# A change to a kernel

A Trainium2 kernel in raw Bass. Each change is traced through the code before it is run; then its result is given, and at the end why.

## The inputs

From the reference program:

~~~python
D_MODEL = 1024
BATCH = 1
SEQ = 1024
DEPTH = 1
MEM_LEN = 256
ROPE_THETA = 10000.0
MAX_POS_OFFSET = 1024
RET_HEADS = 4
RET_DK = 64
RET_DV = 64
RET_CHUNK = 128
RET_W = RET_HEADS * RET_DV
SGU_GROUPS = 4
SGU_DIM = 64
SGU_CHUNK = 128
SGU_W = SGU_GROUPS * SGU_DIM
MLA_HEADS = 8
MLA_Q_RANK = 256
MLA_KV_RANK = 128
MLA_NOPE = 64
MLA_ROPE = 32
MLA_V = 64
MLA_W = MLA_HEADS * MLA_V
ATTN_BLOCK = 128
D_MIX = RET_W + SGU_W + MLA_W
IN_COLS = 4 * RET_W + 2 * SGU_W + MLA_Q_RANK + MLA_KV_RANK + MLA_ROPE
XA_HEADS = 4
XA_DIM = 128
XA_W = XA_HEADS * XA_DIM
N_EXPERTS = 16
N_GROUPS = 4
EXPERTS_PER_GROUP = N_EXPERTS // N_GROUPS
TOP_K = 2
D_EXPERT = 256
DEEPNORM_ALPHA = (2 * DEPTH) ** 0.25
DEEPNORM_BETA = (8 * DEPTH) ** -0.25
LN_EPS = 1e-5
kernel_name = 'hybrid_retention_sgu_mla_moe'
~~~

The reference program's inputs, by name, type and shape:

~~~text
x: float32 [1, 1024, 1024]
mem: float32 [1, 256, 1024]
positions: int32 [1, 1024]
w_in: float32 [1, 1024, 1952]
w_out: float32 [1, 1024, 1024]
sgu_ln_g: float32 [1, 256]
sgu_ln_b: float32 [1, 256]
sgu_w: float32 [1, 4, 128, 128]
sgu_b: float32 [1, 4, 128]
mla_q_norm_g: float32 [1, 256]
mla_w_uq: float32 [1, 256, 768]
mla_kv_norm_g: float32 [1, 128]
mla_w_ukv: float32 [1, 128, 1024]
xa_wq: float32 [1, 1024, 512]
xa_wk: float32 [1, 1024, 512]
xa_wv: float32 [1, 1024, 512]
xa_wo: float32 [1, 512, 1024]
ln_mix_g: float32 [1, 1024]
ln_mix_b: float32 [1, 1024]
ln_xa_g: float32 [1, 1024]
ln_xa_b: float32 [1, 1024]
ln_moe_g: float32 [1, 1024]
ln_moe_b: float32 [1, 1024]
router_w: float32 [1024, 16]
router_bias: float32 [16]
expert_w_gate: float32 [1, 16, 1024, 256]
expert_w_up: float32 [1, 16, 1024, 256]
expert_w_down: float32 [1, 16, 256, 1024]
~~~

## The kernel

This version passes the check below. Parts that the changes do not touch are left out, as marked.

~~~python
import math
import concourse.bass as bass
import numpy as np
from concourse import mybir
f32 = mybir.dt.float32
f32r = mybir.dt.float32r
i32 = mybir.dt.int32
bf16 = mybir.dt.bfloat16
ACT = mybir.ActivationFunctionType
ALU = mybir.AluOpType
AX = mybir.AxisListType
P = 128
S, D = 1024, 1024
NT = S // P
KD = D // P
MEM = 256
RH, RD = 4, 64
RW = RH * RD
SG, SD = 4, 64
SW = SG * SD
MH, NOPE, ROPE, MV = 8, 64, 32, 64
MQ = NOPE + ROPE
QR, KVR = 256, 128
MW = MH * MV
XH, XD = 4, 128
XW = XH * XD
NE, NG, EG, DE = 16, 4, 4, 256
CAP = 192
SLOTS = NE * CAP
NOWHERE = 65535
RUN = [g * EG + e for e in range(EG) for g in range(NG)]
EPS = 1e-5
ALPHA = 2.0 ** 0.25
MLA_SCALE = MQ ** -0.5
XA_SCALE = XD ** -0.5
NEG = -1.0e30
CH_QK, CH_VG, CH_UV, CH_LAT = range(4)
CHUNK_W = [2 * RW, 2 * RW, 2 * SW, QR + KVR + ROPE]
CHUNK_AT = [0, 2 * RW, 4 * RW, 4 * RW + 2 * SW]
IN_COLS = sum(CHUNK_W)
C_ID, C_MASK, C_DEC, C_QDEC, C_INNER, C_ST, C_FREQ, C_TRI = 0, 128, 256, 768, 1024, 1280, 1282, 1346
C_COLS = 1474
NF = 64
SBUF_BASE = 16640
def constants():
    c = np.zeros((P, C_COLS), np.float64)
    r = np.arange(P)
    lg = np.log1p(-(2.0 ** (-5.0 - np.arange(RH))))
    c[:, C_ID:C_ID + P] = np.eye(P)
    c[:, C_MASK:C_MASK + P] = np.where(r[None, :] <= r[:, None], 0.0, NEG)
    for h in range(RH):
        diff = r[None, :] - r[:, None]
        dec = np.where(diff >= 0, np.exp(lg[h] * np.maximum(diff, 0)), 0.0) * RD ** -0.5
        c[:, C_DEC + P * h:C_DEC + P * (h + 1)] = dec
        c[:, C_INNER + RD * h:C_INNER + RD * (h + 1)] = (np.exp(lg[h] * (P - 1 - r)) * RD ** -0.5)[:, None]
        rows = slice(RD * (h % 2), RD * (h % 2) + RD)
        c[rows, C_QDEC + P * (h // 2):C_QDEC + P * (h // 2) + P] = np.exp(lg[h] * (r + 1))[None, :]
        c[rows, C_ST + h // 2] = np.exp(lg[h] * P)
    fr, fm = ((10000.0 ** (-np.arange(0, d, 2, dtype=np.float32) / np.float32(d)).astype(np.float64))
              .astype(np.float32) for d in (RD, ROPE))
    c[:, C_FREQ:C_FREQ + NF] = np.concatenate([fr, fm, fm])[None, :]
    c[:, C_TRI:C_TRI + P] = (r[:, None] <= r[None, :])
    return c.astype(np.float32)
class Shared:
    pass
def placer(nc):
    def at(name, kib, shape, dt=f32):
        return nc.alloc_sbuf_tensor_at(name, shape, dt, offset=SBUF_BASE + int(kib * 1024))
    return at
def over(ap, shape):
    return ap.broadcast_to(shape)
def project(nc, k):
    at, A = k.at, k.dram
    RAWX, RAWW = 4, 8
    xhi = at("xhi", 73, [P, KD, S], f32r)
    xlo = at("xlo", 105, [P, KD, S], f32r)
    whi = at("whi", 137, [P, KD, 512], f32r)
    wlo = at("wlo", 153, [P, KD, 512], f32r)
    xraw = at("xraw", 169, [P, RAWX, S])
    wraw = at("wraw", 185, [P, RAWW, 512])
    ta = at("rope_a", 201, [P, 512])
    tb = at("rope_b", 203, [P, 512])
    ang = at("ang", 12, [P, NT, NF])
    turns = at("turns", 14, [P, NT, NF])
    posi = at("posi", 205, [P, NT], i32)
    posf = at("posf", 205.125, [P, NT])
    ssq = at("ssq", 205.25, [P, NT, 2])
    stat = at("stat", 205.5, [P, 6])
    mv = at("mv", 205.625, [P, 2])
    rs = at("rs", 205.75, [P, 2])
    halfs = at("halfs", 205.875, [P, 2])
    junk = at("junk", 205.9375, [P, 256])
    gsg = at("sgu_g", 10, [P, SW])
    bsg = at("sgu_bb", 11, [P, SW])
    x_loaded = [k.sem(f"x_loaded{i}") for i in range(RAWX)]
    w_loaded = [k.sem(f"w_loaded{i}") for i in range(RAWW)]
    small_loaded = k.sem("small_loaded")
    norm_loaded = k.sem("norm_loaded")
    x_hi_done = k.sem("x_hi_done")
    x_lo_done = k.sem("x_lo_done")
    w_hi_done = k.sem("w_hi_done")
    w_lo_done = k.sem("w_lo_done")
    w_slice_used = k.sem("w_slice_used")
    unit_summed = k.sem("unit_summed")
    unit_taken = k.sem("unit_taken")
    act_part = k.sem("act_part")
    dve_chain = k.sem("dve_chain")
    var_ready = k.sem("var_ready")
    rstd_ready = k.sem("rstd_ready")
    pool_chain = k.sem("pool_chain")
    angles = k.sem("angles")
    tables = k.sem("tables")
    with nc.psum_tensor("unit_ps", [P, 4, 512], f32) as ps, \
            nc.Block() as block:
        units = [(c, t) for c in (CH_QK, CH_LAT, CH_UV, CH_VG) for t in range(NT)]
        order = [CH_QK, CH_LAT, CH_UV, CH_VG]
        BANKS = 4
        def slice_free(eng, c, s):
            if c and s < KD - 1:
                eng.wait_ge(w_slice_used, (c - 1) * (KD - 1) + s + 1)
            elif c:
                eng.wait_ge(unit_summed, c * NT)
        def next_slices(u, split_w):
            c = u // NT
            if u % NT == NT - 1 and c < 3:
                for s in range(KD - 1):
                    split_w(c + 1, s)
            elif c and u % NT == 0:
                split_w(c, KD - 1)
        @block.sync
        def _(sp):
            for c in range(4):
                for s in range(KD):
                    n = c * KD + s
                    if c == 0:
                        if s >= RAWX:
                            sp.wait_ge(x_lo_done, s - RAWX + 1)
                        sp.dma_start(xraw[:, s % RAWX, :], A["xT"][s]).then_inc(x_loaded[s % RAWX], 16)
                    if n >= RAWW:
                        sp.wait_ge(w_lo_done, n - RAWW + 1)
                    w = CHUNK_W[order[c]]
                    o = CHUNK_AT[order[c]]
                    sp.dma_start(wraw[:, s, 0:w], A["w_in"][s * P:(s + 1) * P, o:o + w]).then_inc(w_loaded[s], 16)
                    if n == 2:
                        sp.dma_start(k.cst[:], A["cst"]).then_inc(small_loaded, 16)
                        sp.dma_start(posi[:], A["positions"]).then_inc(small_loaded, 16)
                if c == 0:
                    sp.dma_start(gsg[:], over(A["sgu_ln_g"], [P, SW])).then_inc(norm_loaded, 16)
                    sp.dma_start(bsg[:], over(A["sgu_ln_b"], [P, SW])).then_inc(norm_loaded, 16)
            sp.wait_ge(w_lo_done, 4 * KD)
            sp.dma_start(k.gq[:], A["q_norm_g"]).then_inc(k.up_loaded, 16)
            sp.dma_start(k.gkv[:], A["kv_norm_g"]).then_inc(k.up_loaded, 16)
            sp.dma_start(k.sgb[:], A["sgu_bT"]).then_inc(k.up_loaded, 16)
            sp.dma_start(k.wuq[:], A["w_uq"].rearrange("(k p) n -> p k n", p=P)).then_inc(k.up_loaded, 16)
            sp.dma_start(k.wukv[:], A["w_ukv"]).then_inc(k.up_loaded, 16)
            sp.dma_start(k.wsg[:], A["sgu_wT"]).then_inc(k.up_loaded, 16)
        @block.scalar
        def _(act):
            def split_w(c, s):
                n = c * KD + s
                w = CHUNK_W[order[c]]
                act.wait_ge(w_loaded[s], 16 * (c + 1))
                slice_free(act, c, s)
                act.activation(whi[:, s, 0:w], wraw[:, s, 0:w], ACT.Copy).then_inc(w_hi_done, 1)
            for s in range(KD):
                act.wait_ge(x_loaded[s % RAWX], 16 * (s // RAWX + 1))
                act.activation(xhi[:, s, :], xraw[:, s % RAWX, :], ACT.Copy).then_inc(x_hi_done, 1)
                split_w(0, s)
                if s == KD - 1:
                    act.wait_ge(angles, 1)
                    act.activation(k.sin[:], ang[:], ACT.Sin).then_inc(tables, 1)
                    act.wait_ge(angles, 2)
                    act.activation(k.cos[:], turns[:], ACT.Sin).then_inc(tables, 1)
            n_part = 0
            for u, (c, t) in enumerate(units):
                b = u % BANKS
                next_slices(u, split_w)
                act.wait_ge(unit_summed, u + 1)
                if c == CH_VG:
                    act.activation(k.rv[:, t, :], ps[:, b, 0:RW], ACT.Copy).then_inc(act_part, 1)
                    if t >= 2:
                        act.wait_ge(unit_taken, u - 1)
                    act.activation(xraw[:, t % 2, 0:RW], ps[:, b, RW:2 * RW], ACT.Tanh, scale=0.5).then_inc(act_part, 1)
                elif c == CH_UV:
                    act.activation(k.su[:, t, :], ps[:, b, 0:SW], ACT.Copy).then_inc(act_part, 1)
                elif c == CH_LAT:
                    if t:
                        act.wait_ge(act_part, 2 * t)
                    act.activation(junk[:, 0:QR], ps[:, b, 0:QR], ACT.Square, accum_out=ssq[:, t, 0:1]).then_inc(act_part, 1)
                    act.wait_ge(act_part, 2 * t + 1)
                    act.activation(junk[:, 0:KVR], ps[:, b, QR:QR + KVR], ACT.Square, accum_out=ssq[:, t, 1:2]).then_inc(act_part, 1)
        @block.tensor
        def _(pe):
            def part(u, s):
                c, t = units[u]
                ci, b, w = u // NT, u % BANKS, CHUNK_W[c]
                if ci == 0 and t == 0:
                    pe.wait_ge(x_lo_done, s + 1)
                if t == 0:
                    pe.wait_ge(w_lo_done, ci * KD + s + 1)
                hi, lo = xhi[:, s, t * P:(t + 1) * P], xlo[:, s, t * P:(t + 1) * P]
                o = ps[:, b, 0:w]
                pe.matmul(o, hi, whi[:, s, 0:w], start=(s == 0), stop=False)
                pe.matmul(o, hi, wlo[:, s, 0:w], start=False, stop=False)
                last = pe.matmul(o, lo, whi[:, s, 0:w], start=False, stop=(s == KD - 1))
                if s == KD - 1:
                    last.then_inc(unit_summed, 1)
                elif t == NT - 1:
                    last.then_inc(w_slice_used, 1)
            for s in range(KD):
                for u in range(BANKS):
                    part(u, s)
            for u in range(BANKS, len(units)):
                pe.wait_ge(unit_taken, u - BANKS + 1)
                for s in range(KD):
                    part(u, s)
        @block.vector
        def _(dve):
            chain = [0]
            def link(ins):
                chain[0] += 1
                ins.then_inc(dve_chain, 1)
                dve.wait_ge(dve_chain, chain[0])
            def split_w(c, s):
                n = c * KD + s
                w = CHUNK_W[order[c]]
                dve.wait_ge(w_hi_done, n + 1)
                dve.tensor_tensor(wlo[:, s, 0:w], wraw[:, s, 0:w], whi[:, s, 0:w].bitcast(f32), ALU.subtract)\
                   .then_inc(w_lo_done, 1)
# ... lines 230 to 250 left out
            def prepare_weights():
                dve.wait_ge(k.up_loaded, 96)
                for s in range(2):
                    last = dve.tensor_scalar(k.wuq[:, s, :], k.wuq[:, s, :], k.gq[:, s:s + 1], None, ALU.mult)
                last.then_inc(k.up_ready, 1)
                dve.tensor_scalar(k.wukv[:], k.wukv[:], k.gkv[:, 0:1], None, ALU.mult).then_inc(k.up_ready, 1)
                dve.tensor_tensor(k.wsg[:], k.wsg[:], over(k.cst[:, None, C_TRI:C_TRI + P], [P, SG, P]), ALU.mult)\
                   .then_inc(k.up_ready, 1)
# ... lines 259 to 310 left out
            def link(ins):
                chain[0] += 1
                ins.then_inc(pool_chain, 1)
                pool.wait_ge(pool_chain, chain[0])
# ... lines 315 to 327 left out
def prepare(nc, k):
# ... lines 329 to 346 left out
    HD = 4 * MQ
# ... lines 348 to 374 left out
    with nc.psum_tensor("banks2", [P, 8, 512], f32) as ps, \
# ... lines 376 to 378 left out
            def latents_T(t):
                if t:
                    pe.wait_ge(kr_copied, t)
                pe.transpose(ps[:, 0, 0:P], k.cq[:, t, 0:P], ident)
                pe.transpose(ps[:, 0, P:2 * P], k.cq[:, t, P:2 * P], ident)
                pe.transpose(ps[:, 0, 2 * P:3 * P], k.ckv[:, t, :], ident)
                pe.transpose(ps[0:ROPE, 0, 3 * P:4 * P], k.kr[:, t, :], ident).then_inc(lat_t, 1)
            def ret_T(t):
                if t:
                    pe.wait_ge(qk_copied, t)
                for j in range(4):
                    last = pe.transpose(ps[:, 1, j * P:(j + 1) * P], k.qk[:, t, j * P:(j + 1) * P], ident)
                last.then_inc(qk_t, 1)
# ... lines 392 to 451 left out
            def copy_latents(t):
                act.wait_ge(lat_t, t + 1)
                act.activation(lat[:, t % 2, :], ps[:, 0, 0:QR + KVR], ACT.Copy).then_inc(lat_copied, 1)
                act.wait_ge(qk_t, t + 1)
                if t >= 2:
                    act.wait_ge(qd_made, t - 1)
                act.activation(qkt[:, t % 2, :], ps[:, 1, :], ACT.Copy).then_inc(qk_copied, 1)
# ... lines 459 to 482 left out
            def link(ins):
                chain[0] += 1
                ins.then_inc(dve_chain, 1)
                dve.wait_ge(dve_chain, chain[0])
# ... lines 487 to 542 left out
            def link(ins):
                chain[0] += 1
                ins.then_inc(pool_chain, 1)
                pool.wait_ge(pool_chain, chain[0])
# ... lines 547 to 557 left out
def attend(nc, k):
# ... lines 559 to 577 left out
    with nc.psum_tensor("s_ps", [P, 2, 2, 512], f32) as sps, \
            nc.psum_tensor("t_ps", [P, 2, 512], f32) as tps, \
            nc.psum_tensor("o_ps", [P, 2, 512], f32) as ops, \
            nc.Block() as block:
        @block.sync
        def _(sp):
            for s in range(KD):
                sp.dma_start(k.w_out_raw[:, s, :], A["w_out"][s * P:(s + 1) * P, :]).then_inc(k.w_out_loaded, 16)
            sp.wait_ge(zeroed, 2)
            for t in range(SLOTS // P):
                sp.dma_start(k.xs_dram[t * P:(t + 1) * P, :], zeros[:]).then_inc(k.rows_zeroed, 16)
                sp.dma_start(k.z_dram[t * P:(t + 1) * P, :], zeros[:]).then_inc(k.rows_zeroed, 16)
            sp.dma_start(k.info_dram.rearrange("(p r) c -> p (r c)", p=P), no_info[:]).then_inc(k.rows_zeroed, 16)
        def parts(u):
            i, h = units[u]
            return [(h, 0, i + 1), (h + 1, 0, i + 1)] if i < 4 else [(h, 0, 4), (h, 4, i + 1)]
        @block.tensor
        def _(pe):
            def scores(u):
                i = units[u][0]
                if u >= 2:
                    pe.wait_ge(exps, 2 * (u - 1))
                for j, (h, a, z) in enumerate(parts(u)):
                    last = pe.matmul(sps[:, u % 2, j, 0:(z - a) * P], k.qT[0:MQ, h, i * P:(i + 1) * P], k.kT[0:MQ, h, a * P:z * P],
                                     start=True, stop=True)
                last.then_inc(scored, 1)
            def turn(u):
                pe.wait_ge(exps, 2 * (u + 1))
                for j, (h, a, z) in enumerate(parts(u)):
                    if u:
                        pe.wait_ge(pT_copied if j == 0 else pT_copied_act, u)
                    for m in range(z - a):
                        last = pe.transpose(tps[:, j, m * P:(m + 1) * P], prob[:, u % 2, j, m * P:(m + 1) * P], ident)
                    last.then_inc(p_t, 1)
# ... lines 612 to 656 left out
            def link(ins):
                chain[0] += 1
                ins.then_inc(dve_chain, 1)
                dve.wait_ge(dve_chain, chain[0])
            def take(i):
                dve.wait_ge(pv_done, units.index((i + 1, 0)) if i + 1 < NT else len(units))
                link(dve.reciprocal(rinv[:, i, :], rsum[:, i, :]))
                dve.tensor_tensor(k.mixB[:, i, :].rearrange("p (h d) -> p h d", d=MV),
                                  ops[:, i % 2, :].rearrange("p (h d) -> p h d", d=MV),
                                  over(rinv[:, i, :, None], [P, MH, MV]), ALU.mult).then_inc(o_taken, 1)
# ... lines 667 to 690 left out
        def _(pool):
            pool.memset(zeros[:], 0.0).then_inc(zeroed, 1)
            pool.memset(no_info[:].bitcast(i32), NOWHERE).then_inc(zeroed, 1)
def mix_out(nc, k):
    at, A, cst = k.at, k.dram, k.cst
# ... lines 696 to 719 left out
    with nc.psum_tensor("mixT_ps", [P, 2, 2, 512], f32) as tps, \
            nc.psum_tensor("mix_acc", [P, 2, 2, 512], f32) as acc, \
# ... lines 722 to 738 left out
            def turn(t):
                if t >= 2:
                    pe.wait_ge(m_lo, t - 1)
                for j in range(KD):
                    src = k.mixA if j < 4 else k.mixB
                    last = pe.transpose(tps[:, t % 2, j // 4, (j % 4) * P:(j % 4 + 1) * P],
                                        src[:, t, (j % 4) * P:(j % 4 + 1) * P], ident)
                last.then_inc(mix_t, 1)
# ... lines 747 to 789 left out
            def link(ins):
                chain[0] += 1
                ins.then_inc(dve_chain, 1)
                dve.wait_ge(dve_chain, chain[0])
            def rest(t):
                dve.wait_ge(m_hi, t + 1)
                dve.tensor_tensor(mlo[:, t % 2].rearrange("p s c -> p (s c)"), tps[:, t % 2].rearrange("p j c -> p (j c)"),
                                  mhi[:, t % 2].rearrange("p s c -> p (s c)").bitcast(f32), ALU.subtract).then_inc(m_lo, 1)
            def norm(t):
                dve.wait_ge(rstd_ready, t + 1)
                link(dve.scalar_tensor_tensor(tmp[:], x1[:, t, :], mv[:, t % 2, 0:1], g[:], ALU.subtract, ALU.mult))
                link(dve.scalar_tensor_tensor(x1[:, t, :], tmp[:], rs[:, t % 2:t % 2 + 1], b[:], ALU.mult, ALU.add))
# ... lines 802 to 829 left out
            def link(ins):
                chain[0] += 1
                ins.then_inc(pool_chain, 1)
                pool.wait_ge(pool_chain, chain[0])
# ... lines 834 to 838 left out
def cross_attend(nc, k):
# ... lines 840 to 890 left out
    info_made = k.info_made
    info_i = k.info[:].bitcast(i32)
    weights_made, ov_made, ov_sum, consts_made = k.sem("weights_made"), k.sem("over_made"), k.sem("over_summed"), k.sem("consts6")
    ident = cst[:, C_ID:C_ID + P]
    x1 = k.x1
# ... lines 896 to 906 left out
    BATCHES = [(0, 4), (4, 6), (6, 8)]
    with nc.psum_tensor("x_tps", [P, 2, 512], f32) as tps, nc.psum_tensor("x_qps", [P, 512], f32) as qps, \
            nc.psum_tensor("x_sps", [P, 2, 512], f32) as sps, nc.psum_tensor("x_ops", [P, 512], f32) as ops, \
            nc.psum_tensor("x_acc", [P, 2, 512], f32) as acc, nc.Block(no_gpsimd_drain=True) as block:
# ... lines 911 to 926 left out
        def _(pe):
            def turn(t):
                if t >= 2:
                    pe.wait_ge(pT_taken, t - 1)
                if t >= 4:
                    pe.wait_ge(x2_copied, t - 3)
                for j in range(KD):
                    last = pe.transpose(tps[:, j // 4, (j % 4) * P:(j % 4 + 1) * P], x1[:, t, j * P:(j + 1) * P], ident)
                last.then_inc(x_t, 1)
# ... lines 936 to 946 left out
            def turn_queries(t):
                pe.wait_ge(q_taken, t + 1)
                for h in range(XH):
                    last = pe.transpose(qps[:, h * P:(h + 1) * P], qtok[:, h * P:(h + 1) * P], ident)
                last.then_inc(q_t, 1)
            def scores(t):
                pe.wait_ge(qT_taken, t + 1)
                if t:
                    pe.wait_ge(exps, XH * t)
                for h in range(XH):
                    last = pe.matmul(sps[:, h // 2, (h % 2) * MEM:(h % 2 + 1) * MEM], qT[:, h, :], k.xkT[:, h, :], start=True, stop=True)
                last.then_inc(scored, 1)
            def turn_probs(t):
                pe.wait_ge(scaled, t + 1)
                pe.wait_ge(x_lo, t + 2 if t + 1 < NT else NT)
                for j in range(2 * XH):
                    last = pe.transpose(tps[:, j // 4, (j % 4) * P:(j % 4 + 1) * P],
                                        prob[:, j // 2, (j % 2) * P:(j % 2 + 1) * P], ident)
                last.then_inc(p_t, 1)
# ... lines 966 to 976 left out
            def turn_x2(t):
                pe.wait_ge(x2_made, t + 1)
                if t > NT - 3:
                    pe.wait_ge(x2_copied, t)
                pe.wait_ge(pT_taken, min(NT, t + 3))
                for j in range(KD):
                    last = pe.transpose(tps[:, j // 4, (j % 4) * P:(j % 4 + 1) * P], x1[:, t, j * P:(j + 1) * P], ident)
                last.then_inc(x2_t, 1)
# ... lines 985 to 994 left out
            def place(n):
                lo, hi = BATCHES[n]
                pe.wait_ge(chosen, n + 1)
                if n == 0:
                    pe.wait_ge(consts_made, 3)
                    pe.wait_ge(exps, XH * NT)
                o = sps[:, n % 2, 0:NE * (hi - lo)]
# ... lines 1002 to 1021 left out
            def memory_values(m):
                for s in range(KD):
                    last = pe.matmul(acc[:, m, :], k.memT[:, s, m * P:(m + 1) * P], k.wv[:, s, :], start=(s == 0), stop=(s == KD - 1))
                last.then_inc(v_sum, 1)
# ... lines 1026 to 1059 left out
            def x_high(t):
                act.wait_ge(x_t, t + 1)
                if t:
                    act.wait_ge(q_sum, t)
                act.activation(xhi[:].rearrange(flat), tps[:].rearrange(flat), ACT.Copy).then_inc(x_hi, 1)
            def copy_x2(t):
                act.wait_ge(x2_t, t + 1)
                if t:
                    act.wait_ge(logit, t)
                act.activation(x2T[:].rearrange("p s c -> p (s c)"), tps[:].rearrange(flat), ACT.Copy).then_inc(x2_copied, 1)
            def negated(t):
                act.wait_ge(logit, t + 1)
                act.activation(neg_exp[:, t, :], qps[:, 0:NE], ACT.Exp, scale=-1.0).then_inc(neg_done, 1)
# ... lines 1073 to 1111 left out
        def _(dve):
            chain = [0]
            def link(ins):
                chain[0] += 1
                ins.then_inc(dve_chain, 1)
                dve.wait_ge(dve_chain, chain[0])
            def x_rest(t):
                dve.wait_ge(x_hi, t + 1)
                dve.tensor_tensor(xlo[:].rearrange(flat), tps[:].rearrange(flat), xhi[:].rearrange(flat).bitcast(f32), ALU.subtract)\
                   .then_inc(x_lo, 1)
            def residual(t):
                dve.wait_ge(summed, t + 1)
                dve.scalar_tensor_tensor(x1[:, t, :], x1[:, t, :], ALPHA, acc[:].rearrange(flat), ALU.mult, ALU.add).then_inc(taken, 1)
                dve.wait_ge(taken, t + 1)
                for j in range(2):
                    last = dve.bn_stats(st[:, j, :], x1[:, t, 512 * j:512 * j + 512])
                link(last)
                dve.bn_aggr(mv[:, t % 2, :], st[:].rearrange(flat)).then_inc(var_ready, 1)
            def norm(t):
                if t == 0:
                    dve.wait_ge(loaded, 48)
                dve.wait_ge(rstd_ready, t + 1)
                link(dve.scalar_tensor_tensor(tmp[:], x1[:, t, :], mv[:, t % 2, 0:1], g[:], ALU.subtract, ALU.mult))
                dve.scalar_tensor_tensor(x1[:, t, :], tmp[:], rs[:, t % 2:t % 2 + 1], b[:], ALU.mult, ALU.add).then_inc(x2_made, 1)
                dve.wait_ge(x2_made, t + 1)
            def rank_of(out, b, v):
                n = v.shape[1]
                for j in range(4):
                    if j < 3:
                        last = dve.tensor_tensor(b[:, j, :, j + 1:4], over(v[:, :, j:j + 1], [P, n, 3 - j]), v[:, :, j + 1:4], ALU.is_ge)
                    if j:
                        last = dve.tensor_tensor(b[:, j, :, 0:j], over(v[:, :, j:j + 1], [P, n, j]), v[:, :, 0:j], ALU.is_gt)
                link(last)
                link(dve.tensor_reduce(out, b.rearrange("p j n i -> p n i j"), AX.X, ALU.add))
# ... lines 1146 to 1153 left out
                r = rank[:, t].rearrange("p t g e -> p (t g) e")
                p = picked[:, t].rearrange("p t g e -> p (t g) e")
                rank_of(r, beats[:, :, NG * lo:NG * hi, :], v)
                link(dve.tensor_scalar(r, r, 2.0, None, ALU.is_lt))
                link(dve.tensor_tensor(p, r, v, ALU.mult))
                link(dve.tensor_reduce(gsum[:, t, :].rearrange("p t g -> p (t g)"), p, AX.X, ALU.add))
            def choose(n):
                lo, hi = BATCHES[n]
                t = slice(lo, hi)
                rank_of(best[:, t, :], gbeats[:, :, t, :], gsum[:, t, :])
                link(dve.tensor_scalar(best[:, t, :], best[:, t, :], 1.0, None, ALU.is_lt))
                link(dve.tensor_tensor(sel[:, t, :].rearrange("p t (g e) -> p (t g) e", e=EG), rank[:, t].rearrange("p t g e -> p (t g) e"),
                                       over(best[:, t, :].rearrange("p t g -> p (t g)")[:, :, None], [P, NG * (hi - lo), EG]), ALU.mult))
                dve.tensor_copy(sel_b[:, t, :], sel[:, t, :]).then_inc(chosen, 1)
                link(dve.tensor_tensor(gate[:, t, :], sel[:, t, :], score[:, t, :], ALU.mult))
                link(dve.tensor_reduce(den[:, t], gate[:, t, :], AX.X, ALU.add))
                link(dve.tensor_scalar(den[:, t], den[:, t], ALPHA, None, ALU.mult))
                link(dve.reciprocal(den[:, t], den[:, t]))
                dve.tensor_tensor(comb[:, t, :], gate[:, t, :], over(den[:, t][:, :, None], [P, hi - lo, NE]), ALU.mult)\
                   .then_inc(weights_made, 1)
            def number(n):
                lo, hi = BATCHES[n]
                t = slice(lo, hi)
                dve.wait_ge(placed, n + 1)
                at_row = sps[:, n % 2, 0:NE * (hi - lo)].rearrange("p (t e) -> p t e", e=NE)
                dve.scalar_tensor_tensor(fits[:, t, :], at_row, float(CAP) + 0.5, sel[:, t, :], ALU.is_lt, ALU.mult)
                link(dve.tensor_tensor(val[:, t, :], at_row, over(base[:].rearrange("p g e -> p (g e)")[:, None, :], [P, hi - lo, NE]), ALU.add))
                link(dve.tensor_tensor(val[:, t, :], val[:, t, :], fits[:, t, :], ALU.mult))
                dve.tensor_reduce(code[:, t, 0], val[:, t, :], AX.X, ALU.max)
                link(dve.tensor_reduce(code[:, t, 1], val[:, t, :], AX.X, ALU.add))
                link(dve.tensor_tensor(code[:, t, 1], code[:, t, 1], code[:, t, 0], ALU.subtract))
                link(dve.tensor_scalar(none[:, t, :], code[:, t, :], 0.5, float(NOWHERE + 1), ALU.is_lt, ALU.mult))
                dve.scalar_tensor_tensor(k.slot[:, t, :], code[:, t, :], -1.0, none[:, t, :], ALU.add, ALU.add).then_inc(slots_made, 1)
            def describe(n):
                lo, hi = BATCHES[n]
                t = slice(lo, hi)
                dve.wait_ge(slots_made, n + 1)
                dve.wait_ge(weights_made, n + 1)
                if n == 0:
                    dve.wait_ge(consts_made, 5)
                shape = [P, hi - lo, 2, NE]
                link(dve.tensor_tensor(of_slot[:, t], over(val[:, t, None, :], shape), over(code[:, t, :, None], shape), ALU.is_equal))
                link(dve.tensor_tensor(of_slot[:, t], of_slot[:, t], over(comb[:, t, None, :], shape), ALU.mult))
                dve.tensor_reduce(k.info[:, t, :, 0], of_slot[:, t], AX.X, ALU.add).then_inc(info_made, 1)
                dve.tensor_copy(info_i[:, t, 0, 1], k.slot[:, t, 1]).then_inc(info_made, 1)
            def take_values(m):
                dve.wait_ge(v_sum, m + 1)
                dve.tensor_copy(k.xv[:, m, :], acc[:, m, :]).then_inc(v_taken, 1)
            x_rest(0)
            take_values(0)
            for t in range(NT + 1):
                if t:
                    dve.wait_ge(o_hi, t)
                    dve.tensor_tensor(olo[:].rearrange(flat), ops[:], ohi[:].rearrange(flat).bitcast(f32), ALU.subtract)\
                       .then_inc(o_lo, 1)
                if t < NT:
                    dve.wait_ge(scored, t + 1)
                    for j in range(2):
                        last = dve.tensor_reduce(nmx[:, 2 * j:2 * j + 2], sps[:, j, :].rearrange("p (h m) -> p h m", m=MEM), AX.X, ALU.max, negate=True)
                    last.then_inc(maxed, 1)
                if t == NT:
                    choose(0)
                if t + 1 < NT:
                    x_rest(t + 1)
                if t < NT:
                    dve.wait_ge(exps, XH * (t + 1))
                    link(dve.reciprocal(rinv[:], rsum[:]))
                    dve.tensor_tensor(prob[:], prob[:], over(rinv[:, :, None], [P, XH, MEM]), ALU.mult).then_inc(scaled, 1)
                if t >= 2:
                    norm(t - 2)
                if t == 0:
                    take_values(1)
                    dve.memset(beats[:], 0.0)
                    link(dve.memset(gbeats[:], 0.0))
                    for s in range(XH):
                        dve.wait_ge(w_hi, s + 1)
                        dve.tensor_tensor(k.xwo_lo[:, s, :], rawo[:, s, :], k.xwo_hi[:, s, :].bitcast(f32), ALU.subtract).then_inc(w_lo, 1)
                if t == NT:
                    number(0)
                if t:
                    residual(t - 1)
                if t == NT - 1:
                    rank_experts(0)
            norm(NT - 1)
            rank_experts(1)
            choose(1)
            rank_experts(2)
            number(1)
            choose(2)
            number(2)
            for n in range(3):
                describe(n)
            dve.wait_ge(slots_made, 3)
            link(dve.tensor_tensor(over_cap[:], sel[:], fits[:], ALU.subtract))
            link(dve.tensor_reduce(den[:, 0:1], over_cap[:], AX.XY, ALU.add))
            dve.tensor_copy(ovsum[:], den[:, 0:1]).then_inc(ov_made, 1)
            dve.wait_ge(weights_made, 3)
            dve.tensor_tensor(k.comb_over[:].rearrange("p t (e g) -> p t g e", g=NG), over_cap[:].rearrange("p t (g e) -> p t g e", e=EG),
                              comb[:].rearrange("p t (g e) -> p t g e", e=EG), ALU.mult)
            dve.wait_ge(ov_sum, 1)
            link(dve.tensor_copy(k.over_flag[:], ops[0:1, 0:1]))
        @block.gpsimd
        def _(pool):
            chain = [0]
            def link(ins):
                chain[0] += 1
                ins.then_inc(pool_chain, 1)
                pool.wait_ge(pool_chain, chain[0])
            def scatter(n):
                pool.wait_ge(slots_made, n + 1)
                if n == 0:
                    pool.wait_ge(k.rows_zeroed, 16 * (2 * (SLOTS // P) + 1))
                for t in range(*BATCHES[n]):
                    pool.wait_ge(x2_made, t + 1)
                    for j in range(2):
                        pool.indirect_dma_start(k.xs_dram, bass.IndirectOffsetOnAxis(ap=k.slot[:, t, j:j + 1], axis=0), x1[:, t, :], None,
                                                bounds_check=SLOTS - 1, oob_is_err=False)\
                            .then_inc(k.rows_scattered, 16)
            imprecise = dict(allow_small_or_imprecise_dtypes=True)
            pool.memset(ones[:], 1.0).then_inc(consts_made, 1)
            pool.tensor_copy(tri[:], cst[:, C_TRI:C_TRI + P]).then_inc(consts_made, 1)
            pool.iota(base[:], [[CAP, NG], [NG * CAP, EG]], base=0, channel_multiplier=0, **imprecise).then_inc(consts_made, 1)
            pool.memset(info_i, NOWHERE).then_inc(consts_made, 1)
            pool.wait_ge(consts_made, 4)
            pool.iota(info_i[:, :, 0, 2], [[P, NT]], base=0, channel_multiplier=1).then_inc(consts_made, 1)
            link(pool.memset(half[:], -0.5))
            for t in range(NT):
                pool.wait_ge(var_ready, t + 1)
                link(pool.tensor_scalar(mv[:, t % 2, 1:2], mv[:, t % 2, 1:2], EPS, None, ALU.add))
                pool.tensor_tensor(rs[:, t % 2:t % 2 + 1], mv[:, t % 2, 1:2], half[:], ALU.pow).then_inc(rstd_ready, 1)
            for n in range(3):
                scatter(n)
def experts(nc, k):
    at, A, cst = k.at, k.dram, k.cst
    B1 = CAP - P
    ROWS = (P, B1)
    dn_hi = at("e_dn_hi", 12, [P, 2, 4, 512], f32r)
    dn_lo = at("e_dn_lo", 28, [P, 2, 4, 512], f32r)
    rows = [[at(f"x_rows{b}{c}", 44 + 8 * c + 4 * b, [ROWS[c], D]) for c in range(2)] for b in range(2)]
    z = [at(f"z{c}", 60 + 4 * c, [ROWS[c], D]) for c in range(2)]
    tmp = [at(f"ln3_tmp{c}", 68 + 4 * c, [ROWS[c], D]) for c in range(2)]
    o = [at(f"ln3_out{c}", 76 + 4 * c, [ROWS[c], D]) for c in range(2)]
    junk = at("ln3_junk", 84, [P, D])
    g, b_ = k.g3, k.b3
    gate_up, dn_raw = k.e_gu, k.e_dn
    xT = at("xgT", 137, [P, KD, CAP])
    hh = at("h", 143, [P, 2, CAP])
    act_g = at("silu_g", 144.5, [P, 2, CAP])
    hhi = at("h_hi", 146, [P, 2, CAP], f32r)
    hlo = at("h_lo", 147.5, [P, 2, CAP], f32r)
    info = at("slot_info", 149, [P, NE, 2, 4])
    wgt = at("slot_weight", 149.5, [P, 2, 2])
    ids = at("slot_ids", 149.53125, [P, 2, 2, 2], i32)
    zsum = at("z_sums", 149.5625, [P, 2, 2])
    nmean = at("z_neg_mean", 149.59375, [P, 2])
    sq = at("z_squares", 149.625, [P, 2])
    rs = at("z_rstd", 149.65625, [P, 2])
    half = at("minus_half", 149.6875, [P, 2])
    share = at("minus_share", 149.71875, [P, 1])
    ident = cst[:, C_ID:C_ID + P]
    info_i = info[:].bitcast(i32)
    gu_loaded, dn_loaded = k.gu_loaded, k.dn_loaded
    rows_loaded = [k.sem("rows_loaded_even"), k.sem("rows_loaded_odd")]
    info_loaded, consts_made, weight_read, ids_read = k.sem("info_loaded"), k.sem("consts7"), k.sem("weight_read"), k.sem("ids_read")
    rows_t, x_done = k.sem("rows_t"), k.sem("xT_done")
    dn_hi_done, dn_lo_done = k.sem("dn_hi_done"), k.sem("dn_lo_done")
    gsum, silu, hmul, hhi_done, hlo_done = k.sem("gu_sum"), k.sem("silu_done"), k.sem("h_mul"), k.sem("hhi_done"), k.sem("hlo_done")
    ysum, z_made, z_stored, held, held_sp = (k.sem(x) for x in ("y_sum", "z_made", "z_stored", "held", "held_sp"))
    low_gathered = [k.sem("low_gathered_even"), k.sem("low_gathered_odd")]
    mean_made, squared, var_made, rstd_made = k.sem("z_mean_made"), k.sem("z_squared"), k.sem("z_var_made"), k.sem("z_rstd_made")
    centred, out_made, out_scattered = k.sem("z_centred"), k.sem("out_made"), k.sem("out_scattered")
    out_free = k.sem("out_free")
    UNITS = [(0, 0), (0, 1), (1, 0), (1, 1)]
    BANK = [0, 1, 2, 0]
    def steps(eng, step):
        with eng.Fori(0, NE // 2 - 1) as i:
            for b in range(2):
                step(lambda a, c: i * (2 * a) + (b * a + c), lambda a, c: i * a + c, i * 2 + b, b, False)
        for e in (NE - 2, NE - 1):
            step(lambda a, c: e * a + c, lambda a, c: e // 2 * a + c, e, e % 2, e == NE - 1)
    with nc.psum_tensor("rowsT_ps", [P, 3, 512], f32) as tps, nc.psum_tensor("h_ps", [P, 2, 512], f32) as hps, \
            nc.psum_tensor("y_ps", [P, 3, 512], f32) as yps, nc.Block(no_gpsimd_drain=True) as block:
        @block.sync
        def _(sp):
            k.any_over["sp"] = sp.value_load(k.over_flag[0:1, 0:1], min_val=0, max_val=2 * S)
            def hold(sem, value):
                sp.wait_ge(sem, value)
                sp.sem_inc(held_sp, 1)
            def fetch(row, b):
                for c in range(2):
                    sp.dma_start(rows[b][c][:], k.xs_dram[bass.ds(row + c * P, ROWS[c]), :]).then_inc(rows_loaded[b], 16)
            sp.wait_ge(k.rows_scattered, 16 * 2 * NT)
            for e in range(2):
                fetch(e * CAP, e)
            sp.wait_ge(k.info_scattered, 16 * 2 * NT)
            slots = k.info_dram.rearrange("(n c) w -> c n w", c=CAP)
            for c in range(2):
                sp.dma_start(info[0:ROWS[c], :, c, :], slots[c * P:c * P + ROWS[c]]).then_inc(info_loaded, 16)
            def step(n, h, e, b, last):
                if not last:
                    hold(dn_lo_done, n(4, 4))
                    sp.dma_start(dn_raw[:], A["w_dn"][bass.ds(n(1, 1), 1)].rearrange("a s p n -> p (a s) n")).then_inc(dn_loaded, 16)
                if not isinstance(e, int):
                    hold(gsum, n(2, 2))
                    sp.dma_start(gate_up[:, b], A["w_gu"][bass.ds(n(1, 2), 1)].rearrange("a s p n -> p (a s) n")).then_inc(gu_loaded[b], 16)
                hold(z_stored, n(32, 128))
                for c in range(2):
                    hold(z_made, n(4, 2 * c + 6))
                    sp.dma_start(k.z_dram[bass.ds(n(CAP, c * P), ROWS[c]), :], z[c][:]).then_inc(z_stored, 16)
                if not isinstance(e, int):
                    fetch(n(CAP, 2 * CAP), b)
            steps(sp, step)
        @block.gpsimd
        def _(pool):
            k.any_over["pool"] = pool.value_load(k.over_flag[0:1, 0:1], min_val=0, max_val=2 * S)
            def hold(sem, value):
                pool.wait_ge(sem, value)
                pool.sem_inc(held, 1)
            pool.wait_ge(k.info_made, 6)
            for t in range(NT):
                for j in range(2):
                    pool.indirect_dma_start(k.info_dram, bass.IndirectOffsetOnAxis(ap=k.slot[:, t, j:j + 1], axis=0), k.info[:, t, j, :], None,
                                            bounds_check=SLOTS - 1, oob_is_err=False).then_inc(k.info_scattered, 16)
            pool.sem_inc(z_stored, 128)
            pool.sem_inc(out_free, 2)
            pool.sem_inc(rstd_made, 1)
            pool.memset(info_i[64:P, :, 1, :], NOWHERE).then_inc(consts_made, 1)
            pool.wait_ge(consts_made, 1)
            pool.memset(sq[:], float(D)).then_inc(consts_made, 1)
            pool.memset(zsum[:], 0.0).then_inc(consts_made, 1)
            pool.memset(half[:], -0.5).then_inc(consts_made, 1)
            pool.memset(share[:], -1.0 / D).then_inc(consts_made, 1)
            pool.memset(rs[:], 1.0).then_inc(consts_made, 1)
            for c in range(2):
                pool.memset(tmp[c][:], 0.0).then_inc(consts_made, 1)
            pool.wait_ge(consts_made, 8)
            pool.wait_ge(info_loaded, 32)
            def read_info(e, b):
                pool.tensor_copy(wgt[:, b, :], info[:, bass.ds(e, 1), :, 0].rearrange("p a c -> p (a c)")).then_inc(weight_read, 1)
                pool.tensor_copy(ids[:, b], info_i[:, bass.ds(e, 1), :, 1:3].rearrange("p a c w -> p (a c) w")).then_inc(ids_read, 1)
            def gather_low(b):
                for c in range(2):
                    pool.indirect_dma_start(rows[b][c][:], None, k.z_dram, bass.IndirectOffsetOnAxis(ap=ids[0:ROWS[c], b, c, 0:1], axis=0),
                                            bounds_check=SLOTS - 1, oob_is_err=False).then_inc(low_gathered[b], 16)
            read_info(0, 0)
            pool.wait_ge(rows_t, 1)
            pool.wait_ge(ids_read, 1)
            gather_low(0)
            def step(n, h, e, b, last):
                if not last:
                    hold(z_made, n(4, 4))
                    read_info(n(1, 1), 1 - b)
                    hold(ids_read, n(1, 2))
                    hold(z_stored, n(32, 64))
                    hold(rows_t, n(1, 2))
                    gather_low(1 - b)
                hold(squared, n(2, 2))
                pool.tensor_scalar(sq[:], sq[:], 1.0 / D, EPS / ALPHA ** 2, ALU.mult, ALU.add).then_inc(var_made, 1)
                hold(var_made, n(1, 1))
                hold(out_made, n(2, 2))
                pool.tensor_tensor(rs[:], sq[:], half[:], ALU.pow).then_inc(rstd_made, 1)
                for c in range(2):
                    hold(out_made, n(2, c + 3))
                    pool.indirect_dma_start(A["out"], bass.IndirectOffsetOnAxis(ap=ids[0:ROWS[c], b, c, 1:2], axis=0), o[c][:], None,
                                            bounds_check=S - 1, oob_is_err=False).then_inc(out_scattered, 16)
                hold(out_scattered, n(32, 32))
                pool.sem_inc(out_free, 1)
            steps(pool, step)
            pool.wait_ge(z_stored, 32 * NE + 128)
        @block.tensor
        def _(pe):
            k.any_over["pe"] = pe.value_load(k.over_flag[0:1, 0:1], min_val=0, max_val=2 * S)
            def turn(b, n):
                pe.wait_ge(rows_loaded[b], n)
                for s in range(KD):
                    pe.transpose(tps[:, s // 4, (s % 4) * P:(s % 4 + 1) * P], rows[b][0][:, s * P:(s + 1) * P], ident)
                for s in range(KD):
                    last = pe.transpose(tps[:, 2, s * B1:(s + 1) * B1], rows[b][1][:, s * P:(s + 1) * P], ident[0:B1, 0:B1])
                last.then_inc(rows_t, 1)
            turn(0, 32)
            def step(n, h, e, b, last):
                pe.wait_ge(x_done, n(1, 1))
                pe.wait_ge(gu_loaded[b], h(16, 16))
                for m in range(2):
                    pe.wait_ge(hmul, n(2, m + 1))
                    for gu in range(2):
                        w = slice(gu * DE + m * P, gu * DE + (m + 1) * P)
                        for s in range(KD):
                            end = pe.matmul(hps[:, m, gu * CAP:(gu + 1) * CAP], gate_up[:, b, s, w], xT[:, s, :], start=(s == 0), stop=(s == KD - 1))
                    end.then_inc(gsum, 1)
                if not last:
                    turn(1 - b, h(32, 32 * (1 + b)))
                def down(u, f):
                    c, j = UNITS[u]
                    w = 2 * f + j
                    hi, lo = (t[:, f, c * P:c * P + ROWS[c]] for t in (hhi, hlo))
                    out = yps[0:ROWS[c], BANK[u], :]
                    pe.matmul(out, hi, dn_hi[:, b, w, :], start=(f == 0), stop=False)
                    pe.matmul(out, hi, dn_lo[:, b, w, :], start=False, stop=False)
                    return pe.matmul(out, lo, dn_hi[:, b, w, :], start=False, stop=(f == 1))
                pe.wait_ge(dn_lo_done, n(4, 4))
                pe.wait_ge(hlo_done, n(2, 1))
                for u, free in ((0, 4), (1, 2), (2, 3)):
                    pe.wait_ge(z_made, n(4, free))
                    down(u, 0)
                pe.wait_ge(hlo_done, n(2, 2))
                for u in range(3):
                    down(u, 1).then_inc(ysum, 1)
                pe.wait_ge(z_made, n(4, 5))
                down(3, 0)
                down(3, 1).then_inc(ysum, 1)
            steps(pe, step)
        @block.scalar
        def _(act):
            k.any_over["act"] = act.value_load(k.over_flag[0:1, 0:1], min_val=0, max_val=2 * S)
            def rows_over():
                for j in range(2):
                    act.activation(xT[:, 4 * j:4 * j + 4, 0:P], tps[:, j, :].rearrange("p (s c) -> p s c", c=P), ACT.Copy)
                act.activation(xT[:, :, P:CAP], tps[:, 2, 0:KD * B1].rearrange("p (s c) -> p s c", c=B1), ACT.Copy).then_inc(x_done, 1)
            def split_down(b):
                for s in range(4):
                    act.activation(dn_hi[:, b, s, :], dn_raw[:, s, :], ACT.Copy).then_inc(dn_hi_done, 1)
            act.sem_inc(ysum, 8)
            act.wait_ge(dn_loaded, 16)
            split_down(0)
            act.wait_ge(rows_t, 1)
            rows_over()
            def step(n, h, e, b, last):
                for m in range(2):
                    act.wait_ge(gsum, n(2, m + 1))
                    act.wait_ge(hmul, n(2, m + 1))
                    act.activation(act_g[:, m, :], hps[:, m, 0:CAP], ACT.Silu).then_inc(silu, 1)
                    act.wait_ge(hmul, n(2, m + 3))
                    act.wait_ge(ysum, n(4, 8))
                    act.activation(hhi[:, m, :], hh[:, m, :], ACT.Copy).then_inc(hhi_done, 1)
                if not last:
                    act.wait_ge(rows_t, n(1, 2))
                    act.wait_ge(gsum, n(2, 2))
                    rows_over()
                    act.wait_ge(dn_loaded, n(16, 32))
                    act.wait_ge(ysum, n(4, 8))
                    split_down(1 - b)
                for c in range(2):
                    act.wait_ge(mean_made, n(2, c + 1))
                    act.wait_ge(rstd_made, n(1, 1))
                    act.activation(junk[0:ROWS[c], :], z[c][:], ACT.Square, bias=nmean[0:ROWS[c], c:c + 1], accum_out=sq[0:ROWS[c], c:c + 1]).then_inc(squared, 1)
                    act.wait_ge(squared, n(2, c + 1))
            steps(act, step)
        @block.vector
        def _(dve):
            k.any_over["dve"] = dve.value_load(k.over_flag[0:1, 0:1], min_val=0, max_val=2 * S)
            def split_down(b, n):
                for s in range(4):
                    dve.wait_ge(dn_hi_done, n(4, s + 1))
                    dve.tensor_tensor(dn_lo[:, b, s, :], dn_raw[:, s, :], dn_hi[:, b, s, :].bitcast(f32), ALU.subtract).then_inc(dn_lo_done, 1)
            def put_out(n):
                dve.wait_ge(rstd_made, n(1, 1))
                dve.wait_ge(out_free, n(1, 1))
                for c in range(2):
                    r = slice(0, ROWS[c])
                    dve.scalar_tensor_tensor(o[c][:], tmp[c][:], rs[r, c:c + 1], b_[r, :], ALU.mult, ALU.add).then_inc(out_made, 1)
            dve.sem_inc(hmul, 2)
            dve.sem_inc(z_made, 4)
            split_down(0, lambda a, c: c)
            dve.wait_ge(k.gains_loaded, 32)
            dve.wait_ge(consts_made, 8)
            def step(n, h, e, b, last):
                for m in range(2):
                    dve.wait_ge(silu, n(2, m + 1))
                    dve.tensor_tensor(hh[:, m, :], act_g[:, m, :], hps[:, m, CAP:2 * CAP], ALU.mult).then_inc(hmul, 1)
                    dve.wait_ge(hhi_done, n(2, m + 1))
                    dve.tensor_tensor(hlo[:, m, :], hh[:, m, :], hhi[:, m, :].bitcast(f32), ALU.subtract).then_inc(hlo_done, 1)
                put_out(n)
                dve.wait_ge(weight_read, n(1, 1))
                dve.wait_ge(low_gathered[b], h(32, 32))
                dve.wait_ge(z_stored, n(32, 128))
                for u, (c, j) in enumerate(UNITS):
                    r, f = slice(0, ROWS[c]), slice(512 * j, 512 * j + 512)
                    dve.wait_ge(ysum, n(4, u + 9))
                    dve.scalar_tensor_tensor(z[c][:, f], yps[r, BANK[u], :], wgt[r, b, c:c + 1], rows[b][c][:, f], ALU.mult, ALU.add,
                                             accum_out=zsum[r, c, j:j + 1]).then_inc(z_made, 1)
                for c in range(2):
                    r = slice(0, ROWS[c])
                    dve.wait_ge(z_made, n(4, 2 * c + 6))
                    dve.scalar_tensor_tensor(nmean[r, c:c + 1], zsum[r, c, 0:1], zsum[r, c, 1:2], share[r, :], ALU.add, ALU.mult).then_inc(mean_made, 1)
                for c in range(2):
                    r = slice(0, ROWS[c])
                    dve.wait_ge(mean_made, n(2, c + 1))
                    dve.wait_ge(out_made, n(2, c + 1))
                    dve.scalar_tensor_tensor(tmp[c][:], z[c][:], nmean[r, c:c + 1], g[r, :], ALU.add, ALU.mult).then_inc(centred, 1)
                if not last:
                    split_down(1 - b, lambda a, c: n(a, a + c))
                dve.wait_ge(centred, n(2, 2))
            steps(dve, step)
            put_out(lambda a, c: NE * a + c)
def overflow(nc, k):
    at, A, cst = k.at, k.dram, k.cst
    xT = at("ov_x2T", 12, [P, NT, KD, P])
    xs = at("ov_tile", 44, [P, KD, P])
    gu = at("ov_gate_up", 48, [P, KD, 2 * DE])
    dn = at("ov_down", 64, [P, 4, D // 2])
    gate = at("ov_gate", 72, [P, 2, P])
    hid = at("ov_hidden", 73, [P, 2, P])
    wgt = at("ov_weight", 74, [P, 1])
    ysb = at("ov_y", 76, [P, D])
    ident = cst[:, C_ID:C_ID + P]
    x2 = k.x1
    turned, copied, w_loaded = k.sem("ov_turned"), k.sem("ov_copied"), k.sem("ov_loaded")
    staged, h_sum, silu, h_made = k.sem("ov_staged"), k.sem("ov_h_sum"), k.sem("ov_silu"), k.sem("ov_h_made")
    y_sum, y_out, added = k.sem("ov_y_sum"), k.sem("ov_y_out"), k.sem("ov_added")
    weighted, w_used = k.sem("ov_weighted"), k.sem("ov_w_used")
    g = at("ov_g", 80, [P, D])
    b_ = at("ov_b", 84, [P, D])
    tmp = at("ov_ln_tmp", 88, [P, D])
    st, mv, rs, half = at("ov_st", 92, [P, 2, 6]), at("ov_mv", 92.125, [P, 2]), at("ov_rs", 92.25, [P, 1]), at("ov_half", 92.375, [P, 1])
    gathered, gains, half_made = k.sem("ov_gathered"), k.sem("ov_gains"), k.sem("ov_half_made")
    chain, var_made, out_made, stored = k.sem("ov_chain"), k.sem("ov_var_made"), k.sem("ov_out_made"), k.sem("ov_stored")
    rstd_made = k.sem("ov_rstd_made")
    def over_all(eng, expert, tile):
        with eng.Fori(0, NE) as e:
            expert(e)
            if tile:
                with eng.Fori(0, NT) as t:
                    tile(e * NT + t, e, t)
    with nc.psum_tensor("ovT_ps", [P, 2, 512], f32) as tps, nc.psum_tensor("ov_h_ps", [P, 512], f32) as hps, \
            nc.psum_tensor("ov_y_ps", [P, 2, 512], f32) as yps, nc.Block(no_gpsimd_drain=True) as block:
# ... lines 1580 to 1582 left out
                def expert(e):
                    sp.wait_ge(w_used, e + 1)
                    sp.dma_start(gu[:], A["w_gu"][bass.ds(e, 1)].rearrange("a s p n -> p (a s) n")).then_inc(w_loaded, 16)
                    sp.dma_start(dn[:], A["w_dn"][bass.ds(e, 1)].rearrange("a s p n -> p (a s) n")).then_inc(w_loaded, 16)
# ... lines 1587 to 1634 left out
        def _(act):
            with act.If(k.any_over["act"] > 0):
                def tile(n, e, t):
                    act.wait_ge(h_sum, n + 1)
                    act.activation(gate[:].rearrange("p f c -> p (f c)"), hps[:, 0:2 * P], ACT.Silu).then_inc(silu, 1)
                    act.wait_ge(y_sum, n + 1)
                    act.wait_ge(weighted, n + 1)
                    act.wait_ge(added, n + 1)
                    act.activation(ysb[:], yps[:].rearrange("p j c -> p (j c)"), ACT.Copy, scale=wgt[:]).then_inc(y_out, 1)
                over_all(act, lambda e: None, tile)
# ... lines 1645 to 1682 left out
def program(nc, A, upto=99):
# ... lines 1684 to 1715 left out
    k.xs_dram = nc.dram_tensor("slot_rows", [SLOTS, D], f32).ap()
    k.info_dram = nc.dram_tensor("slot_info", [SLOTS, 4], f32).ap()
    k.z_dram = nc.dram_tensor("slot_sums", [SLOTS, D], f32).ap()
# ... lines 1719 to 1730 left out
    for i, f in enumerate(phases[:upto]):
        used = []
        def sem(name):
            used.append(nc.alloc_semaphore(name))
            return used[-1]
# ... lines 1736 to 1770 left out
def kernel(**inputs):
    import concourse.bacc as bacc
    from concourse.bass_utils import run_bass_kernel_spmd
    nc = bacc.Bacc("TRN2", target_bir_lowering=False, num_devices=1)
    arrays = layouts(**{n: np.asarray(v) for n, v in inputs.items()})
    aps = {n: nc.dram_tensor(n, a.shape, mybir.dt.from_np(a.dtype), kind="ExternalInput").ap() for n, a in arrays.items()}
    aps["out"] = nc.dram_tensor("out", [S, D], f32, kind="ExternalOutput").ap()
    program(nc, aps)
    r = run_bass_kernel_spmd(nc, [arrays], core_ids=[0])
    return r.results[0]["out"].reshape(1, S, D)
~~~

## The check

Each version is built for the chip and then run in the instruction-level simulator with its race detector on. The run must end, and the outputs must be finite and agree with the reference within bounds. A version can fail by a data race, a semaphore race, a deadlock, NaN or inf, wrong values, a read of memory that it has not written, or a refusal by the build. The simulator fills memory that was never written with NaN and refuses most reads of bytes that still belong to an earlier tile.

## Change 1, to the kernel above

~~~diff
--- before.py
+++ after.py
@@ -25,7 +25,7 @@
 XH, XD = 4, 128
 XW = XH * XD
 NE, NG, EG, DE = 16, 4, 4, 256
-CAP = 192
+CAP = 176
 SLOTS = NE * CAP
 NOWHERE = 65535
 RUN = [g * EG + e for e in range(EG) for g in range(NG)]
@@ -1346,6 +1346,7 @@
             for e in range(2):
                 fetch(e * CAP, e)
             sp.wait_ge(k.info_scattered, 16 * 2 * NT)
+            sp.wait_ge(consts_made, 1)
             slots = k.info_dram.rearrange("(n c) w -> c n w", c=CAP)
             for c in range(2):
                 sp.dma_start(info[0:ROWS[c], :, c, :], slots[c * P:c * P + ROWS[c]]).then_inc(info_loaded, 16)
@@ -1369,6 +1370,7 @@
             def hold(sem, value):
                 pool.wait_ge(sem, value)
                 pool.sem_inc(held, 1)
+            pool.memset(info_i, NOWHERE).then_inc(consts_made, 1)
             pool.wait_ge(k.info_made, 6)
             for t in range(NT):
                 for j in range(2):
@@ -1377,7 +1379,6 @@
             pool.sem_inc(z_stored, 128)
             pool.sem_inc(out_free, 2)
             pool.sem_inc(rstd_made, 1)
-            pool.memset(info_i[64:P, :, 1, :], NOWHERE).then_inc(consts_made, 1)
             pool.wait_ge(consts_made, 1)
             pool.memset(sq[:], float(D)).then_inc(consts_made, 1)
             pool.memset(zsum[:], 0.0).then_inc(consts_made, 1)
~~~

### Trace

1. The diff, hunk by hunk.
- Hunk 1: `CAP` 192 to 176. It touches `SLOTS` (3072 to 2816), `B1` (64 to 48), `ROWS`, `xT`, `hh`, `act_g`, `hhi`, `hlo`, `hps`, `tps` bank 2, `base`, `fits`, the three DRAM slot tensors and the zeroing loop in `attend`.
- Hunk 2: SP gains `sp.wait_ge(consts_made, 1)` before the two `info` loads.
- Hunk 3: Pool gains `pool.memset(info_i, NOWHERE)` over all of `info`, with +1 on `consts_made`.
- Hunk 4: the memset of `info_i[64:P, :, 1, :]` and its +1 go.

2. Count on `consts_made` ("consts7"). After the change: the new memset 1, `sq`, `zsum`, `half`, `share`, `rs` 5, two `tmp` memsets 2, total 8. This matches `pool.wait_ge(consts_made, 8)` and `dve.wait_ge(consts_made, 8)`. The removed line carried no wait.

3. Can another increment meet SP's wait for 1? The other seven increments are issued after `pool.wait_ge(consts_made, 1)`, which only the new memset can satisfy. The value 1 therefore means the whole memset is complete, for SP as for Pool.

4. Write order on `info`. The memset now covers partitions 0..127 of both c, which the DMAs `info[0:128, :, 0, :]` and `info[0:48, :, 1, :]` also write. SP issues them after the hunk 2 wait. `read_info` follows `pool.wait_ge(info_loaded, 32)` and reads all 128 partitions; 48..127 of c = 1 hold the memset's 65535. As f32 in `wgt` it is finite and unused, since DVE reads `wgt[r, b, c]` with r = 0:48.

5. Deadlock? The memset follows only `value_load` on Pool and waits on nothing. SP waits `info_scattered` 256, whose DMAs Pool issues after the memset. No cycle forms.

6. Does the earlier memset overwrite bytes still in use? `info` sits at 149 KiB, 16·2·4·4 = 512 bytes, ending at 149.5. The old memset came after `pool.wait_ge(k.info_made, 6)`; the new one comes before it, and covers every partition. The previous block is opened with `no_gpsimd_drain=True`, and Pool's last acts there are `scatter(n)` DMAs reading `k.slot` and `x1`, with no wait on `rows_scattered`. The info scatters that follow read `k.slot` and `k.info`. An overlap of any of these with 149 to 149.5 KiB would be a race. Their placements and those of the cross_attend tensors are left out, so the printed lines show no overlap and cannot exclude one. `pool.value_load(k.over_flag...)` precedes the memset, and `over_flag` is DVE's last write of that phase.

7. DRAM zeroing. 2816 / 128 = 22 exactly, so t = 0..21 covers rows 0..2815. Increments: 2·22 + 1 = 45 DMAs, 720; the wait `16 * (2 * (SLOTS // P) + 1)` is 720. `info_dram` as "(p r) c" gives r = 22, 88 columns; `no_info` must match, and its declaration is left out.

8. Row ranges. `fetch(row, b)`: c = 0 takes 128 rows, c = 1 takes 48 from row + 128. Expert 0: 0..175; expert 1: 176..351. Last loop trip i = 6, b = 1, e = 13: `n(CAP, 2*CAP)` = 6·352 + 176 + 352 = 2640, ending at 2815. The last `z_dram` store, e = 15, c = 1: 2640 + 128 = 2768..2815. All inside `bounds_check` 2815. `slots` has shape [176, 16, 4]; slices 0:128 and 128:176 match `info[0:ROWS[c]]`.

9. PSUM and TensorE. Bank 2 of `tps`: s·48..(s+1)·48, last 336..384, inside 512; `rows_over` reads `0:KD * B1` = 384 with c = 48. The transpose takes [48, 128] with `ident[0:48, 0:48]`, starting at partition 0. `hps`: gate 0..176, up 176..352, one bank per m; the groups run one after the other, so the second `start` clears bits of a finished group only, and the Trainium skill's "PSUM — Partial Sum Buffer" states that bits are cleared, not data. `down` for c = 1: `hhi[:, f, 128:176]`, output `yps[0:48]`, all six matmuls on the same partitions, first with `start`. On f32r operands of 48 columns the Trainium skill does not say.

10. SBUF sizes only shrink: `xT` 5632 bytes of 6 KiB, `hh` 1408 of 1536; fixed offsets stay apart.

11. Routing load. 2048 assignments over 16 experts average 128; capacity 176 makes overflow likelier. `fits` tests `at_row < 176.5`, codes reach at most 15·176 + 176 = 2816, slot 2815. Excess tokens go to `over_cap`, `comb_over` and `overflow`, most of which is left out; whether these inputs reach it cannot be formed from the printed lines.

12. Weighing. No printed line gives a fault. The riskiest new access is the whole-tensor memset against the two `info` DMAs, closed by `sp.wait_ge(consts_made, 1)` together with Pool's own wait at 1. Residual risks, ranked: an unseen overlap for the earlier memset (race), the overflow path being entered, an unseen fixed size or a builder limit at 48. The forecast is a pass.

Verdict before the run: it passes the check (chance of passing: 66 in 100).

### Result

The version passed the check. It also gave the right result on a Trainium2 chip.

## Why change 1 passed

A near version read memory that it had not written, or went out of bounds:

~~~text
RuntimeError: Attempt to read data for sbuf tensor slot_info_7073 (id: 165) accessed memory that's potentially conflicting with
  - xwo_hi_77 (line 68, 
~~~

From that version to this one:

~~~diff
--- before.py
+++ after.py
@@ -1347,4 +1347,5 @@
                 fetch(e * CAP, e)
             sp.wait_ge(k.info_scattered, 16 * 2 * NT)
+            sp.wait_ge(consts_made, 1)
             slots = k.info_dram.rearrange("(n c) w -> c n w", c=CAP)
             for c in range(2):
@@ -1370,4 +1371,5 @@
                 pool.wait_ge(sem, value)
                 pool.sem_inc(held, 1)
+            pool.memset(info_i, NOWHERE).then_inc(consts_made, 1)
             pool.wait_ge(k.info_made, 6)
             for t in range(NT):
@@ -1378,5 +1380,4 @@
             pool.sem_inc(out_free, 2)
             pool.sem_inc(rstd_made, 1)
-            pool.memset(info_i[64:P, :, 1, :], NOWHERE).then_inc(consts_made, 1)
             pool.wait_ge(consts_made, 1)
             pool.memset(sq[:], float(D)).then_inc(consts_made, 1)
~~~

The weak place is `read_info`, which copies all 128 partitions of `info` for both c. The load `info[0:ROWS[c], :, c, :]` fills only `B1` partitions for c = 1. At `CAP = 192`, `B1` was 64 and the memset of `info_i[64:P, :, 1, :]` began exactly where the load ended.

The near version kept that memset with `B1` = 176 − 128 = 48. The 16 partitions 48..63 of c = 1 then had no writer under `slot_info`. The message names `slot_info_7073` against `xwo_hi_77`, an earlier tensor on those bytes. It prints no instruction; the reader is likely `read_info(0, 0)`. The deciding rule comes from the check and its message: most reads of bytes still owned by an earlier tensor are refused, and this one was.

`pool.memset(info_i, NOWHERE)` closes the gap by covering every partition. It now overlaps both loads, so `sp.wait_ge(consts_made, 1)` puts it first. Only the memset can supply that 1, because the other seven increments follow `pool.wait_ge(consts_made, 1)`; the total stays 8. A version without SP's wait: not run.

`wgt` and `ids` are consumed only at `0:ROWS[c]`, so the near version's stale partitions were likely harmless on a chip (not run).

The trace in hindsight. Step 4 decided it: `read_info` reads all 128 partitions, and 48..127 of c = 1 hold the memset's value. Step 3 supplied the order against the loads. The trace did not state that the removed memset would have left 48..63 unwritten.

Steps 6, 7 and 11 rested on left-out lines, and step 9 left 48-column f32r operands open. The pass settles three doubts: no race was reported for the earlier memset, `no_info` fits, and the build and the chip accept width 48. The near message shows that `info` does share bytes with `xwo_hi`. Whether `overflow` was entered is not shown.

To carry over. When a capacity constant shrinks a partial load, compare every hard-coded fill bound such as `64:P` with the new load extent and with the widest read of that tensor. If the fill is widened over the loaded range, check that a semaphore orders it before the load.
